# A change to a kernel

A Trainium2 kernel in raw Bass. Each change is traced through the code before it is run; then its result is given, and at the end why.

## The inputs

From the reference program:

~~~python
D_MODEL = 2048
BATCH = 1
SEQ = 256
DEPTH = 1
DEC_BATCH = 8
DEC_SEQ = 8
PAST_LEN = 1024
PAGE_SIZE = 128
HEAD_DIM = 64
RW_WIDTH = D_MODEL // 2
RW_HEADS = RW_WIDTH // HEAD_DIM
AT_WIDTH = D_MODEL - RW_WIDTH
AT_HEADS = AT_WIDTH // HEAD_DIM
MIX_WIDTH = RW_WIDTH + AT_WIDTH
DECAY_LORA = 64
ICLR_LORA = 64
GATE_LORA = 128
GN_EPS = 64e-5
IDX_HEADS = 16
IDX_DIM = 64
TOPK_MAX = 256
Q_BLOCK = 128
N_BUCKETS = 32
MAX_DISTANCE = 128
MEM_TOKENS = 256
X_HEADS = 4
X_HEAD_DIM = 128
X_WIDTH = X_HEADS * X_HEAD_DIM
N_GROUPS = 4
EXPERTS_PER_GROUP = 8
N_EXPERTS = N_GROUPS * EXPERTS_PER_GROUP
TOP_K_EXPERT = 2
D_EXPERT = 512
MOE_BLOCK = 64
NORM_EPS = 1e-6
RW_SPLITS = [RW_WIDTH, 2 * RW_WIDTH, 3 * RW_WIDTH, 3 * RW_WIDTH + DECAY_LORA, 3 * RW_WIDTH + DECAY_LORA + ICLR_LORA]
RW_PROJ = 3 * RW_WIDTH + DECAY_LORA + ICLR_LORA + GATE_LORA
AT_PROJ = 3 * AT_WIDTH + IDX_HEADS * IDX_DIM + IDX_DIM + IDX_HEADS
PROJ_WIDTH = RW_PROJ + AT_PROJ
~~~

The reference program's inputs, by name, type and shape:

~~~text
x_prompt: float32 [1, 256, 2048]
x_sample: float32 [8, 8, 2048]
mem_prompt: float32 [1, 256, 2048]
cache_k: float32 [1, 80, 128, 16, 64]
cache_v: float32 [1, 80, 128, 16, 64]
cache_idx_k: float32 [1, 80, 128, 64]
page_table: int32 [8, 8]
state_wkv: float32 [1, 8, 16, 64, 64]
state_shift: float32 [1, 8, 3328]
cache_mem_k: float32 [1, 8, 256, 4, 128]
cache_mem_v: float32 [1, 8, 256, 4, 128]
g_mix: float32 [1, 2048]
w_in: float32 [1, 2048, 7504]
mu_shift: float32 [1, 3328]
rw_w0: float32 [1, 1024]
rw_w2: float32 [1, 64, 1024]
rw_a0: float32 [1, 1024]
rw_a2: float32 [1, 64, 1024]
rw_g2: float32 [1, 128, 1024]
rw_kk: float32 [1, 1024]
rw_ka: float32 [1, 1024]
rw_rk: float32 [1, 16, 64]
rw_ln_g: float32 [1, 1024]
rw_ln_b: float32 [1, 1024]
w_out: float32 [1, 2048, 2048]
g_cross: float32 [1, 2048]
g_mem: float32 [1, 2048]
w_cq: float32 [1, 2048, 512]
w_ck: float32 [1, 2048, 512]
w_cv: float32 [1, 2048, 512]
w_co: float32 [1, 512, 2048]
g_ffn: float32 [1, 2048]
w_rg: float32 [1, 2048, 4]
b_rg: float32 [1, 4]
w_re: float32 [1, 2048, 32]
b_re: float32 [1, 32]
w_e1: float32 [1, 32, 2048, 512]
w_e3: float32 [1, 32, 2048, 512]
w_e2: float32 [1, 32, 512, 2048]
rel_bias: float32 [32, 16]
g_final: float32 [2048]
~~~

## The kernel

This version passes the check below. Parts that the changes do not touch are left out, as marked.

~~~python
import math
from contextlib import ExitStack
import numpy as np
import concourse.bass as bass
from concourse import mybir
F32 = mybir.dt.float32
I32 = mybir.dt.int32
ALU = mybir.AluOpType
ACT = mybir.ActivationFunctionType
AXX = mybir.AxisListType.X
P = 128
D = 2048
KT = D // P
SP_, SS = 256, 64
TOK = SP_ + SS
DB, T = 8, 8
TILES = [(0, 128), (128, 128), (256, 64)]
HD = 64
NH = 16
# ... lines 20 to 26 left out
CH = 512
# ... lines 28 to 33 left out
EPS = 1e-6
SLOTS = 64
RING = 6
# ... lines 37 to 41 left out
PRM = {}
# ... lines 43 to 103 left out
CONSTS, CW = consts()
# ... lines 105 to 108 left out
def view(flat, at, *dims, rows=P):
    letters = "abcdef"[:len(dims)]
    z = flat[0:rows, at:at + math.prod(dims)]
    return z.rearrange(f"p ({' '.join(letters)}) -> p {' '.join(letters)}", **dict(zip(letters[1:], dims[1:]))) if len(dims) > 1 else z
def build(nc, I, O, C):
    st = ExitStack()
    with st:
        def keep(name, shape, dt=F32):
            return st.enter_context(nc.sbuf_tensor(name, shape, dt))
        sems = Semaphores(nc, st)
        sem, pool_dma_sem = sems.new, sems.of_pool_dma
        bank = [st.enter_context(nc.psum_tensor(f"bank{i}", [P, 512], F32)) for i in range(8)]
        cm = keep("cm", [P, CONSTS["c_main"].shape[1]])
        cw = lambda n: cm[:, CW[n][0]:CW[n][0] + CW[n][1]]
        prm = keep("prm", [P, 2, P])
        pcol = lambda n: prm[:, PRM[n][0] // P, PRM[n][0] % P:PRM[n][0] % P + PRM[n][1]]
# ... lines 125 to 131 stand in the diff
        ao_d = nc.dram_tensor("ao_d", (P, HP, TOK), F32, kind="Internal").ap()
        mkv_d = nc.dram_tensor("mkv_d", (2, P, 2, XW), F32, kind="Internal").ap()
        with ExitStack() as work_scope:
            work = work_scope.enter_context(nc.sbuf_tensor("work", [P, 16384], F32))
            wf = work[:, :]
# ... lines 137 to 143 stand in the diff
                     "pti": al("pti", [1, DB * NPG], I32), "nms": al("nms", [SS, KEYS]), "aos": al("aos", [P, HP, SS]), "ss": al("ss", [P, DB, RWT]), **A}
                S["ht"] = al("ht", [P, KT, TOK])
                wproj = al("w", [P, 2, KT, PCH])
                S.update(vtp=view(xf, 0, 2, AT), aop=view(xf, 2048, HP, SP_), ikw=view(xf, 5632, 3, 80), fa=view(wf, 0, ATT, TOK), ik2=view(wf, 10560, TOK),
                         iqs=view(wf, 10880, DB, HP, 2, T), wts=view(wf, 11904, 576), nm=view(wf, 12480, 2, SP_))
# ... lines 149 to 193 stand in the diff
    def lasting(self, name):
# ... lines 195 to 207 stand in the diff
    def step(ins):
        n[0] += 1
        ins.then_inc(sem, 1)
# ... lines 211 to 247 stand in the diff
                                gain[:, 4 * q:4 * q + 4].unsqueeze(2).to_broadcast([P, 4, m]), ALU.mult).then_inc(tpr, 1)
    def pe(e):
        for t, m in enumerate(sizes):
            e.wait_ge(hrm, t + 1)
            for q in range(KT // 4):
                g = 4 * t + q
                if g >= 2:
                    e.wait_ge(tpr, g - 1)
# ... lines 256 to 261 left out
PCH = 256
IQ0, K0, V0, Q0 = 1, 9, 17, 25
FILL_SELECT, FILL_PROMPT, FILL_PROMPT0 = KT * (ATT - K0), 112, 16
class Projection:
    def __init__(self, sems, bank, w, ht, fa, fr, win):
        self.bank, self.w, self.ht, self.win = bank, w, ht, win
        self.s_w = [sems.lasting("win0_in"), sems.lasting("win1_in")]
        self.made, self.taken = sems.lasting("f_made"), sems.lasting("f_taken")
# ... lines 270 to 272 left out
        self.dst = [fa[:80, 32, :]] + [fa[:, i, :] for i in at_tiles[1:]] + [fr[:, i, :] for i in range(RWT)]
# ... lines 274 to 290 left out
        for _ in range(count):
# ... lines 292 to 304 left out
    def take(self, a, upto):
        while self.act_at < min(upto, self.n):
            n = self.act_at
            a.wait_ge(self.made, n + 1)
# ... lines 309 to 315 stand in the diff
    junk, bk, rv = frf[:, 0:D], frf[0:32, D:D + REV], frf[0:NH, 0:REV]
    with ExitStack() as tmp:
        al = lambda n, s, d=F32: tmp.enter_context(nc.sbuf_tensor(n, s, d))
        stats = al("stats", [P, 4, 3])
# ... lines 320 to 323 left out
    s_c, s_x, s_prin = sem("consts_in"), [sem(f"x_in{t}") for t in range(3)], (pool_dma_sem("params_in_pool"), sem("params_in_act"))
# ... lines 325 to 328 left out
    act_n, dve_n, pe_n, (tpr, nt) = norm_to_features(
        ph, "mix", x, [m for _, m in TILES], gain, ht, lambda e, t: e.wait_ge(s_x[t], 16), (6, 7), (junk, stats))
# ... lines 331 to 369 left out
        def _(g):
            load_params(g, by_pool, s_prin[0])
            g.wait_ge(s_prin[0], 16 * len(by_pool))
        @block.scalar
        def _(a):
            load_params(a, by_act, s_prin[1])
            act_n(a)
            for i in range(3):
                pj.take(a, i + 1)
                a.wait_ge(rv_made, i + 1)
                a.activation(rv[:, 512 * i:512 * i + 512], bank[5][:NH, :], ACT.Copy).then_inc(rv_read, 1)
            pj.take(a, K0)
        @block.vector
        def _(v):
            for g, r in enumerate(PRM_GROUPS):
                v.wait_ge(s_prt, 2)
                v.tensor_copy(prm[:, g, 0:r], bank[5][:, g * P:g * P + r]).then_inc(s_prm, 1)
            v.wait_ge(s_prm, 2)
            dve_n(v)
            v.wait_ge(ss_turned, 2)
            v.tensor_copy(ss[:, :, :], bank[4][:, 0:208].rearrange("p (b c) -> p b c", b=DB)).then_inc(ss_done, 1)
# ... lines 391 to 414 left out
LORA = {"w2a2": 0, "g2": 1024, "heads": 2048}
MEMX, MEMW, MEMT = 3200, (7296, 0), 11392
def load_recurrent_constants(sp, I, C, S):
    wf, s_lora = S["wf"], S["s_lora"]
    sp.dma_start(view(wf, LORA["w2a2"], NH * HD, rows=64), I["rw_w2"][0]).then_inc(s_lora, 16)
    sp.dma_start(wf[64:P, LORA["w2a2"]:LORA["w2a2"] + NH * HD], I["rw_a2"][0]).then_inc(s_lora, 16)
    sp.dma_start(view(wf, LORA["heads"], CONSTS["c_heads"].shape[1]), C["c_heads"]).then_inc(s_lora, 16)
    sp.dma_start(view(wf, MEMX, 2, D), I["mem_prompt"][0].rearrange("(t p) d -> p t d", p=P)).then_inc(S["s_memx"], 16)
    sp.dma_start(view(wf, LORA["g2"], NH * HD), I["rw_g2"][0]).then_inc(s_lora, 16)
def load_memory_weights(sp, I, S, c):
    dst = view((S["wf"], S["xf"])[c % 2], MEMW[c % 2], KT, PCH)
# ... lines 426 to 432 stand in the diff
        al = lambda n, s, d=F32: tmp.enter_context(nc.sbuf_tensor(n, s, d))
        nr = al("nr", [NH, TOK])
        mst = al("mst", [P, 8])
    w2a2, g2, heads = view(wf, LORA["w2a2"], NH * HD), view(wf, LORA["g2"], NH * HD), view(wf, LORA["heads"], CONSTS["c_heads"].shape[1])
    mx, mw, mt = view(wf, MEMX, 2, D), [view((wf, R["xf"])[i], MEMW[i], KT, PCH) for i in range(2)], view(wf, MEMT, KT, MEM)
# ... lines 438 to 445 stand in the diff
    squashed, sq_ready, bp_ready, le_ready, bon_done, r_free = [sem(n) for n in (
# ... lines 447 to 449 left out
    rr, kk, vv = fr[:, 0:8, :], fr[:, 8:16, :], fr[:, 16:24, :]
    bc = lambda name, n=8: pcol(name)[:, 0:n].unsqueeze(2).to_broadcast([P, n, TOK])
    with nc.Block() as block:
        @block.sync
        def _(sp):
            load_memory_weights(sp, I, R, 1)
            for c in (2, 3):
                sp.wait_ge(mem_made, 2 * c - 2)
                load_memory_weights(sp, I, R, c)
            for i, n in enumerate(("mk_p", "mv_p")):
                sp.wait_ge(mem_taken, 4 * i + 4)
# ... lines 461 to 467 stand in the diff
            v.memset(eps, EPS).then_inc(mem_eps, 1)
            d(v.tensor_tensor(t4, kk, bc("rw_kk"), ALU.mult))
            v.tensor_tensor(t3, t4, t4, ALU.mult).then_inc(sq_ready, 1)
# ... lines 471 to 473 left out
            for j in range(HP):
                v.wait_ge(nb_made, j + 1)
                v.tensor_tensor(t4[:, j, :], t4[:, j, :], bank[4 + j % 2][:, 0:TOK], ALU.mult).then_inc(nb_read, 1)
# ... lines 477 to 553 left out
        def _(e):
# ... lines 555 to 578 left out
            for kind in ("decay", "iclr", "norm", "bonus", "gate"):
# ... lines 580 to 600 left out
                for j in range(8):
                    c = slice(j * P, (j + 1) * P)
                    lhs, rhs = {"decay": (w2a2[0:64, c], fr[0:64, 24, :]), "iclr": (w2a2[64:P, c], fr[64:P, 24, :]),
                                "bonus": (cw("bones"), t5[:, j, :]),
                                "gate": (g2[:, c], fr[:, 25, :])}[kind]
# ... lines 606 to 608 left out
                    n += 1
# ... lines 610 to 616 stand in the diff
    with ExitStack() as tmp:
# ... lines 618 to 620 left out
    wf, xf = R["wf"], R["xf"]
    mts, nns, qys = view(wf, 0, 2, 4, 8, HD), view(wf, 4096, 2, 4, 8, HD), view(wf, 8192, 2, 2, 4, P)
# ... lines 623 to 633 left out
    akv_made, x_begun, xm_made, x_added = sem("akv_made"), sem("x_begun"), sem("xm_made"), sem("x_added")
    sq_made, sq_read, bv_spread, w_spread = sem("sq_made"), sem("sq_read"), sem("bv_spread"), sem("w_spread")
    map_made, map_read, add_read, qy_read = sem("map_made"), sem("map_read"), sem("add_read"), sem("qy_read")
    qy_made, add_made = sem("qy_made"), sem("add_made")
# ... lines 638 to 644 stand in the diff
    MAPB, ADDB = (2, 3), (4, 5)
# ... lines 646 to 650 left out
    EXPORTS = [(hg, b) for hg in range(2) for b in list(range(DB)) + [None]]
# ... lines 652 to 680 left out
    with nc.Block() as block:
        @block.sync
        def _(sp):
            n = 0
            sp.wait_ge(ends_ready, 2)
            for hg in range(2):
                for b in range(DB):
                    if n >= 2:
# ... lines 689 to 694 stand in the diff
            def send(gi, places):
                for place in places:
                    for part, cg, c in parts(gi, place):
                        if part != "export":
                            continue
                        hg, b = EXPORTS[n[0]]
                        n[0] += 1
                        g.wait_ge(so_read, n[0])
                        dst = (O["wkv_p"][0, 0] if b is None else O["wkv_s"][0, b])[8 * hg:8 * hg + 8]
                        g.dma_start(dst.rearrange("h i j -> i h j"), so[:, (n[0] - 1) % 2, :, :].rearrange("i a (p j) -> i (a p) j", p=2)).then_inc(so_out[(n[0] - 1) % 2], 16)
            for k, f0, gi, hg, ti, t0, m, q, hp in quads():
# ... lines 706 to 718 left out
                for dst, col in ((bx, 1), (vx, 3)):
                    for p_ in range(2):
# ... lines 721 to 728 stand in the diff
            n = [0]
            def chain(gi, place):
                for part, cg, c in parts(gi, place):
                    if part == "export":
                        a.wait_ge(so_turned, n[0] + 1)
                        if n[0] >= 2:
                            a.wait_ge(so_out[n[0] % 2], 16 * (n[0] // 2))
                        a.activation(so[:, n[0] % 2, :, :], bank[CHB][:HD, :].rearrange("i (a x) -> i a x", a=4), ACT.Copy).then_inc(so_read, 1)
# ... lines 737 to 772 left out
        def _(v):
# ... lines 774 to 814 left out
            for k, f0, gi, hg, ti, t0, m, q, hp in quads():
# ... lines 816 to 838 left out
                for it in range(nit):
# ... lines 840 to 843 left out
                    v.wait_ge(x_added, 4 * k + it + 1)
                ne = E if ti < 2 else 8
                em = cw("em4" if ti < 2 else "em8").unsqueeze(2).to_broadcast([P, ne, HD])
                for h in range(4):
                    v.tensor_tensor(wx[:, h, 0:ne, :], xx[:, h, HD:P].unsqueeze(1).to_broadcast([P, ne, HD]), em, ALU.mult).then_inc(w_spread, 1)
                for place in places(ti, q, 5):
                    chain(gi, place)
                nf = 2 if ti == 2 else 1
                for f in range(f0, f0 + nf):
                    v.wait_ge(add_made, f + 1)
                    for i in range(2):
                        ins = v.tensor_copy(taken(nns, f, ti, i), bank[ADDB[i]][:, :].rearrange("p (a b j) -> p a b j", a=(8 if ti == 2 else 2), j=HD))
# ... lines 856 to 1051 left out
def mix_product(e, out, fr, w, k, t, start, stop):
    t0, m = TILES[t]
    if t < 2:
        return e.matmul(out[:, :], fr[:, k, t0:t0 + m], w, start=start, stop=stop)
    for a_ in range(2):
# ... lines 1057 to 1068 stand in the diff
    bc = lambda name: pcol(name)[:, 0:8].unsqueeze(2).to_broadcast([P, 8, TOK])
    with nc.Block() as block:
        @block.sync
        def _(sp):
            sp.dma_start(heads[:, :], C["c_heads"]).then_inc(s_c, 16)
            sp.dma_start(fr[:, 8:16, :], ao_d).then_inc(s_ao, 16)
            for c in range(2):
                src = I["w_out"][0].rearrange("(kt p) n -> p kt n", p=P)[:, :, CH * c:CH * c + CH]
                sp.dma_start(w[:, c, KT // 2:, :], src[:, KT // 2:, :]).then_inc(R["s_whigh"][c], 16)
            for t, (t0, m) in enumerate(TILES):
                src = I["x_prompt"][0] if t < 2 else I["x_sample"].rearrange("b t d -> (b t) d")
                sp.dma_start(R["x1"][:m, t, :], src[t0 % SP_:t0 % SP_ + m, :]).then_inc(R["s_x1"], 16)
# ... lines 1081 to 1087 stand in the diff
            def attention_half(count):
                for _ in range(count):
# ... lines 1090 to 1094 left out
                    if k == KT // 2:
                        e.wait_ge(R["s_whigh"][c], 16)
# ... lines 1097 to 1117 left out
        def _(a):
            for n in range(8):
                a.wait_ge(s_made, n + 1)
                a.activation(t2[:, n, :], bank[4 + n % 3][:, 0:TOK], ACT.Copy, scale=-1.0 / HD).then_inc(s_read, 1)
            a.wait_ge(fdone, 1)
            a.wait_ge(s_made, 9)
            a.activation(nr[:, :], bank[4][0:NH, 0:TOK], ACT.Sqrt, scale=1.0 / HD, bias=epsb[0:NH, 0:1]).then_inc(s_read, 1)
        @block.vector
        def _(v):
# ... lines 1127 to 1133 left out
            v.reciprocal(nr[:, :], nr[:, :]).then_inc(sq, 1)
# ... lines 1135 to 1138 left out
            d(v.tensor_tensor(t3, t3, bc("rw_ln_b"), ALU.add))
# ... lines 1140 to 1146 stand in the diff
    kit = frf[:, 2048:3072].rearrange("p (i s) -> p i s", i=2)
    srl = frf[:, 3072:4096]
    ktok = S["aop"][:, :, :].rearrange("p h q -> p (h q)").rearrange("p (i c) -> p i c", i=2)
    with ExitStack() as tmp:
# ... lines 1151 to 1171 left out
    with nc.Block() as block:
        @block.sync
        def _(sp):
# ... lines 1175 to 1186 left out
            for t, (t0, m) in enumerate(TILES):
                for i, n in enumerate("kv"):
                    sp.wait_ge(kt_read, 4 * t + 2 * i + 2)
                    o_ = (O[n + "_p"][0, 0].rearrange("s h d -> s (h d)") if t < 2 else O[n + "_s"][0].rearrange("b s h d -> (b s) (h d)"))
                    src = ktok[:m, t % 2, :] if n == "k" else vtp[:, t, :] if t < 2 else vts[:, :]
                    sp.dma_start(o_[t0 % SP_:t0 % SP_ + m, :], src).then_inc(s_kv[t], 16)
# ... lines 1193 to 1198 stand in the diff
                if b >= 2:
                    g.wait_ge(kit_made, 2 * (b - 1))
                g.tensor_copy(kd[:, b % 2, :, :, :], ki[:, b, :, :].unsqueeze(2).to_broadcast([P, NPG, 2, HD])).then_inc(kd_done, 1)
# ... lines 1202 to 1355 left out
    src = sc if r == 0 else wk[:rows, (r - 1) % 2, 0:nk]
# ... lines 1357 to 1359 left out
def top_mask(v, d, sc, m8, gt, eq, cum, ones, need, topk, out, rows):
# ... lines 1361 to 1368 left out
    d(v.tensor_tensor(gt, gt, eq, ALU.add))
# ... lines 1370 to 1376 stand in the diff
        sm = al("sm", [P, 3, 2, 2])
    bp, lg, pt = view(S["wf"], 12992, 2, 2, SP_), view(S["wf"], 14016, 2, 2, SP_), view(S["wf"], 15040, 2, 4, P)
    s_bp = [sem("bias_in0"), sem("bias_in1")]
    bm_done, qk_made, lg_done, mx_done, ex_done, rc_done = [sem("p_" + n) for n in ("bm", "qk", "logits", "max", "exp", "recip")]
    nrm, pt_made, pt_read, o_made, o_read, qkn_done = [sem("p_" + n) for n in ("norm", "turned", "taken", "o", "o_read", "sample_qk_kept")]
# ... lines 1382 to 1394 left out
    with nc.Block() as block:
        @block.sync
        def _(sp):
            sp.wait_ge(S["s_rv"], 16 * (3 + DB))
            for n, (qt, hp) in enumerate(units):
                nk = P * (qt + 1)
                if n >= 2:
                    sp.wait_ge(lg_done, 2 * (n - 1))
                src = tp_d[2 * hp:2 * hp + 2, :, P * (1 - qt):P * (1 - qt) + nk].rearrange("h p s -> p h s")
                sp.dma_start(bp[:, n % 2, :, 0:nk], src).then_inc(s_bp[n % 2], 16)
                pj.load(sp, pj.free_chunks(ATT + (FILL_PROMPT0 + 2 * max(0, n - 1) * fill) // KT))
# ... lines 1406 to 1411 stand in the diff
                nk = P * (qt + 1)
                g.wait_ge(s_bp[n % 2], 16 * (n // 2 + 1))
                g.tensor_tensor(bp[:, n % 2, :, 0:nk], bp[:, n % 2, :, 0:nk], nm[:, qt, 0:nk].unsqueeze(1).to_broadcast([P, 2, nk]), ALU.add).then_inc(bm_done, 1)
                if n:
                    normalize(g, n - 1)
            normalize(g, len(units) - 1)
# ... lines 1418 to 1450 left out
        def _(a):
            for n, (qt, hp) in enumerate(units):
                nk = P * (qt + 1)
                a.wait_ge(mx_done, n + 1)
                for p_ in range(2):
                    a.activation(lg[:, n % 2, p_, 0:nk], lg[:, n % 2, p_, 0:nk], ACT.Exp, bias=sm[:, 0, n % 2, p_:p_ + 1],
                                 accum_out=sm[:, 1, n % 2, p_:p_ + 1]).then_inc(ex_done, 1)
                if n:
                    take(a, n - 1)
                pj.take(a, ATT + (FILL_PROMPT0 + 2 * n * fill) // KT)
            take(a, len(units) - 1)
            pj.take(a, ATT + FILL_PROMPT // KT)
# ... lines 1463 to 1480 left out
def load_page(sp, I, pti, dst, src, i):
    page = sp.value_load(pti[0:1, i:i + 1], min_val=0, max_val=I["cache_k"].shape[1] - 1)
# ... lines 1483 to 1489 stand in the diff
        al = lambda n, s, d=F32: tmp.enter_context(nc.sbuf_tensor(n, s, d))
# ... lines 1491 to 1521 left out
    with nc.Block() as block:
        @block.sync
        def _(sp):
# ... lines 1525 to 1545 left out
            dst = O["shift_s"][0].rearrange("b (c p) -> (b c) p", p=P)
            for g in range(2):
# ... lines 1548 to 1553 stand in the diff
        def _(g):
            g.wait_ge(S["s_aop"], 16)
            for m in range(DB * NPG // 2):
                if m >= VPN // 2:
                    g.wait_ge(o_pair, m - VPN // 2 + 1)
                for n in range(2):
                    load_page(g, I, pti, vp[:, 2 * (m % (VPN // 2)) + n, :], cv, 2 * m + n).then_inc(s_v[m % (VPN // 2)], 16)
# ... lines 1561 to 1681 left out
        def _(v):
# ... lines 1683 to 1710 left out
            for b in range(DB):
# ... lines 1712 to 1727 left out
                v.tensor_scalar(lg[:, :], lg[:, :], sm[:, 2:3], None, ALU.mult).then_inc(nrm, 1)
# ... lines 1729 to 1735 stand in the diff
        xn = al("xn", [P, 3, D])
        stats = al("stats2", [P, 10])
        ht = al("ht2", [P, KT, TOK])
        sh = al("sh", [SS, CH // 2])
    w = view(S["wf"], 0, 2, KT, CH)
    eps, ssq, root, rstd = stats[:, 0:1], stats[:, 1:4], stats[:, 4:7], stats[:, 7:10]
    s_mkv, s_w = sem("mkv_in"), [sem("wmix0_in"), sem("wmix1_in")]
    t_made, t_read, x_added = sem("mix_tiles"), sem("mix_read"), sem("x1_added")
# ... lines 1744 to 1747 left out
    with nc.Block() as block:
        @block.sync
        def _(sp):
            for i, dst in enumerate((mk, mv)):
                sp.dma_start(dst[:, :, :], mkv_d[i]).then_inc(s_mkv, 16)
            for c in (2, 3):
                sp.wait_ge(t_made, 3 * c - 3)
                sp.dma_start(w[:, c % 2, :, :], kt(I["w_out"][0])[:, :, CH * c:CH * c + CH]).then_inc(s_w[c % 2], 16)
            sp.wait_ge(t_made, 9)
            sp.dma_start(w[:, 0, :, :], kt(I["w_cq"][0])).then_inc(s_w[0], 16)
            for b in range(4):
# ... lines 1759 to 1764 stand in the diff
                a.wait_ge(mt_made, i + 1)
                a.activation(mkt[:, 2 * i:2 * i + 2, :], bank[4 + i][:, :].rearrange("p (h s) -> p h s", h=2), ACT.Copy).then_inc(mt_read, 1)
            a.wait_ge(n_eps, 1)
            for t, (t0, m) in enumerate(TILES):
                a.wait_ge(x_added, 10 + t)
                a.activation(xn[:m, t, :], x1[:m, t, :], ACT.Square, accum_out=ssq[:m, t:t + 1]).then_inc(n_ssq, 1)
                a.wait_ge(n_ssq, t + 1)
                a.activation(root[:m, t:t + 1], ssq[:m, t:t + 1], ACT.Sqrt, scale=1.0 / D, bias=eps[:m, :]).then_inc(n_root, 1)
                a.wait_ge(n_rstd, t + 1)
                a.activation(xn[:m, t, :], x1[:m, t, :], ACT.Copy, scale=rstd[:m, t:t + 1]).then_inc(n_scaled, 1)
            for j in range(XH):
                a.wait_ge(t_made, 12 + j + 1)
                a.activation(qt_[:, j, :], bank[j][:, 0:TOK], ACT.Copy).then_inc(t_read, 1)
# ... lines 1778 to 1811 left out
        def _(e):
# ... lines 1813 to 1852 left out
            for j in range(XH):
                for k in range(KT):
# ... lines 1855 to 1861 stand in the diff
        al = lambda n, s, d=F32: tmp.enter_context(nc.sbuf_tensor(n, s, d))
# ... lines 1863 to 1868 left out
    s_w, s_k, s_v = S["s_wco"], S["s_ck"], sem("cvv_in")
    qk_made, lg_done, mx_done, ex_done, rc_done, nrm = [sem("c_" + n) for n in ("qk", "logits", "max", "exp", "recip", "norm")]
    pt_made, pt_read, o_made, o_read = [sem("c_" + n) for n in ("turned", "taken", "o", "o_read")]
    kt_made, kt_read, qx_zero, qx_ready, x_made, x_added = [sem("c_" + n) for n in ("k_turned", "k_taken", "q_zero", "q_spread", "x_made", "x_added")]
# ... lines 1873 to 1879 left out
    with nc.Block() as block:
        @block.sync
        def _(sp):
# ... lines 1883 to 1888 stand in the diff
                a.dma_start(cvv[:, b, :, :], cvd[b]).then_inc(s_v, 16)
            def exponent(n):
                a.wait_ge(mx_done, n + 1)
                for j in range(nh(UN[n])):
                    a.activation(lg[:, n, j, :], lg[:, n, j, :], ACT.Exp, bias=sm[:, n, 0, j:j + 1], accum_out=sm[:, n, 1, j:j + 1]).then_inc(ex_done, 1)
# ... lines 1894 to 2008 left out
        def _(v):
# ... lines 2010 to 2042 left out
# ... lines 2043 to 2049 stand in the diff
        stats = al("stats3", [P, 4, 3])
# ... lines 2051 to 2073 left out
    an, dn, pn, turned = norm_to_features(ph, "ffn", x1, [m for _, m in TILES], gx, ht, lambda e, t: None, (6, 7), (junk, stats), out=hn, by_row=True)
    ones = cmw(cmo, "ones")
    with nc.Block() as block:
        @block.sync
        def _(sp):
            sp.dma_start(gx[:, :], I["g_ffn"][0].rearrange("(p k) -> p k", p=P)).then_inc(s_gx, 16)
            sp.dma_start(cmo[:, :], S["c_moe"]).then_inc(s_in, 16)
            sp.dma_start(wr[:, :, 0:NG], I["w_rg"][0].rearrange("(p kt) n -> p kt n", p=P)).then_inc(s_in, 16)
            sp.dma_start(wr[:, :, NG:], I["w_re"][0].rearrange("(p kt) n -> p kt n", p=P)).then_inc(s_in, 16)
            sp.dma_start(x1[SS:P, 2, 0:D // 2], x1[0:SS, 2, D // 2:]).then_inc(s_half, 16)
            sp.dma_start(br[:, 0:NG], I["b_rg"][0].partition_broadcast(P)).then_inc(s_in, 16)
            sp.dma_start(br[:, NG:], I["b_re"][0].partition_broadcast(P)).then_inc(s_in, 16)
            for u in range(RING):
# ... lines 2087 to 2092 stand in the diff
        def _(a):
            an(a)
            a.wait_ge(subs, 1)
            a.activation(xg[:, :, :], xg[:, :, :], ACT.Exp).then_inc(exps, 1)
            a.wait_ge(subs, 2)
            a.activation(ex[:, :, :], ex[:, :, :], ACT.Exp).then_inc(exps, 1)
        @block.tensor
        def _(e):
            pn(e)
            e.wait_ge(*turned)
            e.wait_ge(s_in, 80)
            for t, (t0, m) in enumerate(TILES):
                for k in range(KT):
                    ins = e.matmul(bank[t][:m, 0:NG + NE], ht[:, k, t0:t0 + m], wr[:, k, :], start=(k == 0), stop=(k == KT - 1))
                ins.then_inc(r_made, 1)
            e.wait_ge(sel_done, 1)
            for t in range(3):
                for j in range(t + 1):
                    e.matmul(bank[3][:, NE * t:NE * t + NE], ones if j < t else cmw(cmo, "upto"), gt[:, j, :], start=(j == 0), stop=(j == t))
            for j in range(3):
                ins = e.matmul(bank[3][:, NE * 3:NE * 4], ones, gt[:, j, :], start=(j == 0), stop=(j == 2))
            ins.then_inc(rk_made, 1)
# ... lines 2115 to 2160 left out
def load_expert_unit(sp, I, S, p, u, ahead=0):
    w, s_w = S["w"], S["s_w"]
    for a_ in range(2):
# ... lines 2164 to 2168 left out
        if u < 8:
            src = weights.rearrange("(g a) (p kt) n -> g p a kt n", a=2, p=P)
            src = src[0:1] if isinstance(p, int) else src[bass.DynSlice(p, 1)]
            src = src[:, :, a_, 4 * (u % 4):4 * (u % 4) + 4, :].squeeze(0)
            dst = w[:, u % RING, a_, :].rearrange("p (k n) -> p k n", k=4)
        else:
            src = weights.rearrange("(g a) (f p) n -> g p a f n", a=2, p=P)
            src = src[0:1] if isinstance(p, int) else src[bass.DynSlice(p, 1)]
            src = src[:, :, a_, u - 8, :].squeeze(0)
# ... lines 2178 to 2184 stand in the diff
    QS = 4 * SLOTS
    with ExitStack() as tmp:
        al = lambda n, z: tmp.enter_context(nc.sbuf_tensor(n, z, F32))
        ys, oh, og = al("ys", [P, D])[:, :], al("oh", [P, 3, QS])[:, :, :], al("og", [P, 3, QS])[:, :, :]
# ... lines 2189 to 2204 left out
    with nc.Block() as block:
# ... lines 2206 to 2301 left out
        def _(e):
# ... lines 2303 to 2383 left out
                        e.wait_ge(sc_read, NO * g + NO)
# ... lines 2385 to 2391 stand in the diff
        junk = al("junk4", [P, D])
        st_ = al("stats4", [P, 4, 3])
        swap = al("swap", [P, 1])
        gf = al("gf", [P, D])
        gh = al("gh", [P, D // 2])
    s_g, sq, sw, ms, rt, rc, fo, s_o = [sem("f_" + n) for n in ("gain_in", "squares", "swapped", "mean", "root", "recip", "out", "stored")]
    H = D // 2
    width = (D, D, H)
    with nc.Block() as block:
        @block.sync
        def _(sp):
            sp.dma_start(gf[:, :], I["g_final"].partition_broadcast(P)).then_inc(s_g, 16)
            for i in range(2):
                sp.dma_start(gh[SS * i:SS * i + SS, :], I["g_final"][H * i:H * i + H].partition_broadcast(SS)).then_inc(s_g, 16)
            for t in range(2):
                sp.wait_ge(fo, t + 1)
                sp.dma_start(O["y_p"][0, P * t:P * t + P, :], x1[:, t, :]).then_inc(s_o, 16)
            sp.wait_ge(fo, 3)
            ys_ = O["y_s"].rearrange("b t d -> (b t) d")
            for i in range(2):
                sp.dma_start(ys_[:, H * i:H * i + H], x1[SS * i:SS * i + SS, 2, 0:H]).then_inc(s_o, 16)
            sp.wait_ge(s_o, 64)
        @block.scalar
        def _(a):
            for t in range(3):
# ... lines 2417 to 2438 stand in the diff
                xs = x1[:, t, 0:width[t]]
                v.scalar_tensor_tensor(xs, xs, st_[:, 3, t:t + 1], gf[:, :] if t < 2 else gh[:, :], ALU.mult, ALU.mult).then_inc(fo, 1)
# ... lines 2441 to 2462 left out
    for name, shape in _OUTS:
# ... lines 2464 to 2467 left out
~~~

## The check

Each version is built for the chip and then run in the instruction-level simulator with its race detector on. The run must end, and the outputs must be finite and agree with the reference within bounds. A version can fail by a data race, a semaphore race, a deadlock, NaN or inf, wrong values, a read of memory that it has not written, or a refusal by the build. The simulator fills memory that was never written with NaN and refuses most reads of bytes that still belong to an earlier tile. The race detector takes semaphore waits and drains, with what follows from them, as order. Queue order serves between TensorE's matmuls and transposes, except in the row-tile case below; on another engine it does not order a compute instruction's write after an earlier compute instruction's read, whatever the distance. It also counts as data races, when nothing orders them, two engines on one PSUM bank and 32-partition quadrant, reads included; two matmuls from different row tiles of one tiling mode into one bank and quadrant; and two Pool instructions in which different Q7 cores both read or both write the same 16 partitions, the cores being counted from each operand's start partition. A wait on an engine's compute instruction covers its earlier compute instructions. Most reads of SBUF or PSUM bytes last written under another tensor's name are refused, padding included.

## Change 1, to the kernel above

~~~diff
--- before.py
+++ after.py
@@ -125,7 +125,7 @@
         fr = keep("fr", [P, RWT, TOK])
         x1 = keep("x1", [P, 3, D])
         xf = x1[:, :, :].rearrange("p t d -> p (t d)")
-        ph = (nc, pool_dma_sem, sem, bank, cm, cw, pcol, prm, fr)
+        ph = (nc, pool_dma_sem, sem, bank, cm, cw, pcol, prm, fr, sems.retire)
         rev_d = nc.dram_tensor("rev_d", (NH, REV), F32, kind="Internal").ap()
         tp_d = nc.dram_tensor("tp_d", (NH, P, 3 * P), F32, kind="Internal").ap()
         bs_d = nc.dram_tensor("bs_d", (NH, T, KEYS), F32, kind="Internal").ap()
@@ -137,7 +137,7 @@
             A = {"xf": xf, "wf": wf, "x1": x1, "s_rv": sems.lasting("bias_rows_out"), "s_aop": sems.lasting("prompt_attention_out"),
                  "s_lora": sems.lasting("lora_in"), "s_memx": sems.lasting("mem_in"), "s_wm": [sems.lasting(f"wmem{i}_in") for i in range(2)],
                  "s_wlow": [sems.lasting(f"wmix{i}_low_in") for i in range(2)], "s_whigh": [sems.lasting(f"wmix{i}_high_in") for i in range(2)],
-                 "s_x1": sems.lasting("x1_in"), "s_wco": sems.lasting("wco_in"), "s_ck": [sems.lasting(f"ckk_in{i}") for i in range(4)]}
+                 "s_x1": sems.lasting("x1_in"), "s_mkv": sems.lasting("mem_out"), "s_so": [sems.of_pool_dma(f"so_out{i}") for i in range(2)], "s_wco": sems.lasting("wco_in"), "s_ck": [sems.lasting(f"ckk_in{i}") for i in range(4)]}
             with ExitStack() as tmp:
                 al = lambda n, s, d=F32: tmp.enter_context(nc.sbuf_tensor(n, s, d))
                 S = {"vts": al("vts", [SS, AT]), "cd": al("cd", [P, CONSTS["c_dsa"].shape[1]]), "qn": al("qn", [P, HP, SS]), "kn": al("kn", [P, HP, SS]),
@@ -149,45 +149,46 @@
                 S["ki"] = fr[:, 13:, :].rearrange("p n c -> p (n c)")[:, 0:DB * NPG * HD].rearrange("p (b n d) -> p b n d", b=DB, n=NPG)
                 pj = Projection(sems, bank, wproj, S["ht"], S["fa"], fr, I["w_in"][0].rearrange("(kt p) n -> p kt n", p=P))
                 project(ph, I, C, pj, rev_d, tp_d, bs_d, S)
-                sems.clear()
+                sems.next_stage()
                 dsa_select(ph, I, O, pj, rev_d, tp_d, bs_d, S)
-                sems.clear()
+                sems.next_stage()
                 dsa_prompt(ph, I, O, pj, tp_d, ao_d, S)
-                sems.clear()
+                sems.next_stage()
                 sample_attention(ph, I, O, C, pj, bs_d, ao_d, S)
-                sems.clear()
+                sems.next_stage()
             with ExitStack() as tmp:
                 al = lambda n, s, d=F32: tmp.enter_context(nc.sbuf_tensor(n, s, d))
                 R = {"t": [al(f"t{i}", [P, HP, TOK])[:, :, :] for i in range(1, 7)] + [al("ar", [P, 2, HP, TOK])], **A}
                 R["al"] = al
                 rwkv_prepare(ph, I, O, C, mkv_d, R)
-                sems.clear()
+                sems.next_stage()
                 rwkv_core(ph, I, O, R)
-                sems.clear()
+                sems.next_stage()
                 rwkv_finish(ph, I, O, C, ao_d, R)
-                sems.clear()
+                sems.next_stage()
             with ExitStack() as tmp:
                 al = lambda n, s, d=F32: tmp.enter_context(nc.sbuf_tensor(n, s, d))
                 S = {"mk": al("mk", [P, 2, XW]), "mv": al("mv", [P, 2, XW]), "mkt": al("mkt", [P, XH, MEM]), "qt": al("qt", [P, XH, TOK]),
                      "ckk": al("ckk", [P, 4, 2, XW]), **A}
                 mix_out(ph, I, O, mkv_d, S)
-                sems.clear()
+                sems.next_stage()
                 cross(ph, I, O, S)
-                sems.clear()
+                sems.next_stage()
         with ExitStack() as tmp:
             al = lambda n, s, d=F32: tmp.enter_context(nc.sbuf_tensor(n, s, d))
             S = {"x1": x1, "hn": al("hn", [P, 3, D]), "cmo": al("cmo", [P, CONSTS["c_moe"].shape[1]]), "c_moe": C["c_moe"],
                  "gates": al("gates", [P, 3, NE]), "slot": al("slot", [P, 3, NE]), "rounds": al("rounds", [P, 1], I32),
                  "gx": al("gx", [P, KT]), "w": al("wexp", [P, RING, 2, 4 * DE]), "s_w": [sems.lasting(f"wexp_in{i}") for i in range(RING)]}
             route(ph, I, S)
-            sems.clear()
+            sems.next_stage()
             experts(ph, I, S)
-            sems.clear()
+            sems.next_stage()
             finish(ph, I, O, S)
 class Semaphores:
     def __init__(self, nc, kept):
         self.kept = kept
         self.nc, self.live, self.stack = nc, [], ExitStack()
+        self.past, self.past_stack = [], ExitStack()
     def new(self, name):
         self.live.append(self.stack.enter_context(self.nc.semaphore(name)))
         return self.live[-1]
@@ -195,13 +196,13 @@
         return self.kept.enter_context(self.nc.semaphore(name))
     def of_pool_dma(self, name):
         return self.kept.enter_context(self.nc.semaphore(name))
-    def clear(self):
-        with self.nc.Block() as block:
-            @block.sync
-            def _(sp):
-                for s in self.live:
-                    sp.sem_clear(s)
-        self.stack.close()
+    def retire(self, eng):
+        for z in self.past:
+            eng.sem_clear(z)
+        self.past = []
+    def next_stage(self):
+        (self.kept.push if self.past else lambda z: z.close())(self.past_stack.pop_all())
+        self.past, self.past_stack = self.live, self.stack
         self.live, self.stack = [], ExitStack()
 def chain_of(eng, sem):
     n = [0]
@@ -211,37 +212,36 @@
         eng.wait_ge(sem, n[0])
     return step
 def norm_to_features(ph, tag, x, sizes, gain, ht, wait_x, tb, scratch, out=None, by_row=False):
-    nc, pool_dma_sem, sem, bank, cm, cw, pcol, prm, fr = ph
+    nc, pool_dma_sem, sem, bank, cm, cw, pcol, prm, fr, retire = ph
     junk, stats = scratch
     out = x if out is None else out
-    ssq, msq, rtd, rst, hrm, tpm, tpr = [sem(f"{tag}_{n}") for n in
-                                         ("squares", "mean", "root", "recip", "scaled", "turned", "taken")]
+    ssq, eps_set, rtd, rst, hrm, tpm, tpr = [sem(f"{tag}_{n}") for n in
+                                             ("squares", "eps", "root", "recip", "scaled", "turned", "taken")]
     n = len(sizes)
+    eps = stats[:, 1, 0:1]
     def act(a):
         for t, m in enumerate(sizes):
             wait_x(a, t)
-            if t:
-                a.wait_ge(ssq, t)
             a.activation(junk[:m, :], x[:m, t, :], ACT.Square, accum_out=stats[:m, 0, t:t + 1]).then_inc(ssq, 1)
-        for t, m in enumerate(sizes):
-            a.wait_ge(msq, t + 1)
-            a.activation(stats[:m, 2, t:t + 1], stats[:m, 1, t:t + 1], ACT.Sqrt).then_inc(rtd, 1)
-        for t, m in enumerate(sizes):
-            a.wait_ge(rst, t + 1)
-            if by_row:
-                a.activation(out[:m, t, :].rearrange("m (k p) -> m k p", p=P), x[:m, t, :].rearrange("m (p k) -> m k p", p=P),
-                             ACT.Copy, scale=stats[:m, 3, t:t + 1]).then_inc(hrm, 1)
-            else:
-                a.activation(out[:m, t, :], x[:m, t, :], ACT.Copy, scale=stats[:m, 3, t:t + 1]).then_inc(hrm, 1)
+            a.wait_ge(ssq, t + 1)
+            a.wait_ge(eps_set, 1)
+            a.activation(stats[:m, 2, t:t + 1], stats[:m, 0, t:t + 1], ACT.Sqrt, scale=1.0 / D, bias=eps[:m, :]).then_inc(rtd, 1)
     def dve(v):
-        for t, m in enumerate(sizes):
-            v.wait_ge(ssq, t + 1)
-            v.tensor_scalar(stats[:m, 1, t:t + 1], stats[:m, 0, t:t + 1], 1.0 / D, EPS, ALU.mult, ALU.add).then_inc(msq, 1)
-        for t, m in enumerate(sizes):
+        v.memset(eps, EPS).then_inc(eps_set, 1)
+        def scale(t):
+            m = sizes[t]
             v.wait_ge(rtd, t + 1)
             v.reciprocal(stats[:m, 3, t:t + 1], stats[:m, 2, t:t + 1]).then_inc(rst, 1)
+            v.wait_ge(rst, t + 1)
+            src, dst = x[:m, t, :], out[:m, t, :]
+            if by_row:
+                src, dst = src.rearrange("m (p k) -> m k p", p=P), dst.rearrange("m (k p) -> m k p", p=P)
+            v.tensor_scalar(dst, src, stats[:m, 3, t:t + 1], None, ALU.mult).then_inc(hrm, 1)
+        scale(0)
         for t, m in enumerate(sizes):
             for q in range(KT // 4):
+                if q == 2 and t + 1 < n:
+                    scale(t + 1)
                 v.wait_ge(tpm, 4 * t + q + 1)
                 v.tensor_tensor(ht[:, 4 * q:4 * q + 4, 128 * t:128 * t + m],
                                 bank[tb[q % 2]][:, 0:4 * m].rearrange("p (a m) -> p a m", a=4),
@@ -309,7 +309,7 @@
             a.activation(self.dst[n], self.bank[self.bank_no[n]][:self.width[n], 0:TOK], ACT.Copy).then_inc(self.taken, 1)
             self.act_at += 1
 def project(ph, I, C, pj, rev_d, tp_d, bs_d, S):
-    nc, pool_dma_sem, sem, bank, cm, cw, pcol, prm, fr = ph
+    nc, pool_dma_sem, sem, bank, cm, cw, pcol, prm, fr, retire = ph
     ht, ss, cd, pti, ki, ci = S["ht"], S["ss"], S["cd"], S["pti"], S["ki"], I["cache_idx_k"][0]
     frf = fr[:, :, :].rearrange("p n c -> p (n c)")
     x = view(S["wf"], 0, 3, D)
@@ -426,7 +426,7 @@
     src = I[("w_ck", "w_cv")[c // 2]][0].rearrange("(kt p) n -> p kt n", p=P)[:, :, PCH * (c % 2):PCH * (c % 2) + PCH]
     sp.dma_start(dst, src).then_inc(S["s_wm"][c % 2], 16)
 def rwkv_prepare(ph, I, O, C, mkv_d, R):
-    nc, pool_dma_sem, sem, bank, cm, cw, pcol, prm, fr = ph
+    nc, pool_dma_sem, sem, bank, cm, cw, pcol, prm, fr, retire = ph
     t1, t2, t3, t4, t5, t6, ar = R["t"]
     wf, s_lora, s_memx, s_wm = R["wf"], R["s_lora"], R["s_memx"], R["s_wm"]
     with ExitStack() as tmp:
@@ -438,8 +438,9 @@
     mkv = view(R["xf"], 4096, 2, 2, XW)
     junk = t6.rearrange("p a b -> p (a b)")[:, 0:D]
     eps, ssq, root, rstd = mst[:, 0:1], mst[:, 1:3], mst[:, 3:5], mst[:, 5:7]
-    mem_turned, mem_kept, mem_made, mem_taken, mem_ssq, mem_root, mem_rstd, mem_eps, s_mkv = [sem("mem_" + n) for n in (
-        "turned", "turned_kept", "tile_made", "tile_taken", "squares", "root", "recip", "eps", "out")]
+    mem_turned, mem_kept, mem_made, mem_taken, mem_ssq, mem_root, mem_rstd, mem_eps = [sem("mem_" + n) for n in (
+        "turned", "turned_kept", "tile_made", "tile_taken", "squares", "root", "recip", "eps")]
+    s_mkv = R["s_mkv"]
     hs = HeadSums(heads)
     ns_made, nr_root, nr_ready, nb_made, nb_read = [sem(n) for n in ("norm_sums", "norm_root", "norm_recip", "norm_spread", "norm_spread_read")]
     dch = sem("prep_dve_chain")
@@ -461,7 +462,7 @@
                 sp.dma_start(mkv_d[i], mkv[:, i, :, :]).then_inc(s_mkv, 16)
                 for t in range(2):
                     sp.dma_start(O[n][0, 0].rearrange("s h d -> s (h d)")[P * t:P * t + P, :], mkv[:, i, t, :]).then_inc(s_mkv, 16)
-            sp.wait_ge(s_mkv, 96)
+            retire(sp)
         @block.vector
         def _(v):
             d = chain_of(v, dch)
@@ -610,7 +611,7 @@
                     memory({"decay": 0, "iclr": 2, "bonus": 1, "gate": 1}[kind])
             memory(KT * 8 - at[0])
 def rwkv_core(ph, I, O, R):
-    nc, pool_dma_sem, sem, bank, cm, cw, pcol, prm, fr = ph
+    nc, pool_dma_sem, sem, bank, cm, cw, pcol, prm, fr, retire = ph
     t1, t2, t3, t4, t5, t6, ar = R["t"]
     yt = t3
     kk, vv = fr[:, 8:16, :], fr[:, 16:24, :]
@@ -638,7 +639,7 @@
     st_ready, ser_made, y_read, si_turned = sem("state_ready"), sem("step_made"), sem("y_read"), sem("si_turned")
     si_in = [sem("si_in0"), sem("si_in1")]
     so_turned, so_read = sem("so_turned"), sem("so_read")
-    so_out = [pool_dma_sem(f"so_out{i}") for i in range(2)]
+    so_out = R["s_so"]
     cch = sem("core_dve_chain")
     nit = 4
     E = 4
@@ -689,6 +690,7 @@
                         sp.wait_ge(si_turned, n - 1)
                     sp.dma_start(si[:, n % 2, :, :], I["state_wkv"][0, b, 8 * hg:8 * hg + 8].rearrange("h i j -> i h j")).then_inc(si_in[n % 2], 16)
                     n += 1
+            retire(sp)
         @block.gpsimd
         def _(g):
             n = [0]
@@ -721,8 +723,6 @@
                         g.tensor_tensor(dst[:, p_, 0:E, :], tm[:, p_, col, :].unsqueeze(1).to_broadcast([P, E, P]), em, ALU.mult).then_inc(bv_spread, 1)
                 send(gi, range(8 * q, 8 * q + 8))
             send(NGR, range(16))
-            for i in range(2):
-                g.wait_ge(so_out[i], 16 * (len(EXPORTS) // 2))
         @block.scalar
         def _(a):
             ns = 0
@@ -1057,12 +1057,12 @@
         ins = e.matmul(out[SS * a_:SS * a_ + SS, 0:CH // 2], fr[:, k, SP_:], w[:, CH // 2 * a_:CH // 2 * (a_ + 1)], start=start, stop=stop)
     return ins
 def rwkv_finish(ph, I, O, C, ao_d, R):
-    nc, pool_dma_sem, sem, bank, cm, cw, pcol, prm, fr = ph
+    nc, pool_dma_sem, sem, bank, cm, cw, pcol, prm, fr, retire = ph
     t1, t2, t3, t4, t5, t6, ar = R["t"]
     s_made, s_read, sq, fch, fdone = sem("gn_sums"), sem("gn_read"), sem("gn_squares"), sem("gn_chain"), sem("gn_sqrt")
     s_c, s_ao, nb_made, nb_read = sem("gn_consts_in"), sem("attention_in"), sem("gn_spread"), sem("gn_spread_read")
     epsb = R["al"]("gneps", [P, 1])
-    heads = view(t6.rearrange("p a b -> p (a b)"), 0, CONSTS["c_heads"].shape[1])
+    heads = view(t4.rearrange("p a b -> p (a b)"), 0, CONSTS["c_heads"].shape[1])
     w = view(R["wf"], 0, 2, KT, CH)
     hs = HeadSums(heads)
     nr = R["al"]("gnroot", [NH, TOK])
@@ -1081,7 +1081,13 @@
             for c in range(2):
                 src = I["w_out"][0].rearrange("(kt p) n -> p kt n", p=P)[:, :, CH * c:CH * c + CH]
                 sp.dma_start(w[:, c, 0:KT // 2, :], src[:, 0:KT // 2, :]).then_inc(R["s_wlow"][c], 16)
+            retire(sp)
+            sp.wait_ge(R["s_mkv"], 96)
             sp.wait_ge(s_ao, 16)
+        @block.gpsimd
+        def _(g):
+            for z in R["s_so"]:
+                g.wait_ge(z, 16 * (DB + 1))
         @block.tensor
         def _(e):
             at = [0]
@@ -1140,7 +1146,7 @@
             d(v.tensor_tensor(t3, t3, t5, ALU.add))
             d(v.tensor_tensor(fr[:, 0:8, :], fr[:, 0:8, :], t3, ALU.mult))
 def dsa_select(ph, I, O, pj, rev_d, tp_d, bs_d, S):
-    nc, pool_dma_sem, sem, bank, cm, cw, pcol, prm, fr = ph
+    nc, pool_dma_sem, sem, bank, cm, cw, pcol, prm, fr, retire = ph
     fa, ik2, vtp, vts, ikw, nm, cd, iqs, wts, ki, nms = [S[n] for n in ("fa", "ik2", "vtp", "vts", "ikw", "nm", "cd", "iqs", "wts", "ki", "nms")]
     frf = fr[:, 0:13, :].rearrange("p n c -> p (n c)")
     kd = frf[:, 0:2048].rearrange("p (i n a d) -> p i n a d", i=2, n=NPG, a=2)
@@ -1193,6 +1199,7 @@
             pj.load(sp, 19)
             for t in range(3):
                 sp.wait_ge(s_kv[t], 48)
+            retire(sp)
         @block.gpsimd
         def _(g):
             for b in range(DB):
@@ -1370,7 +1377,7 @@
     if out is not None:
         d(v.tensor_scalar(out, gt, -1.0, -NEG, ALU.add, ALU.mult))
 def dsa_prompt(ph, I, O, pj, tp_d, ao_d, S):
-    nc, pool_dma_sem, sem, bank, cm, cw, pcol, prm, fr = ph
+    nc, pool_dma_sem, sem, bank, cm, cw, pcol, prm, fr, retire = ph
     fa, vt, nm, ao = S["fa"], S["vtp"], S["nm"], S["aop"]
     with ExitStack() as tmp:
         al = lambda n, s, d=F32: tmp.enter_context(nc.sbuf_tensor(n, s, d))
@@ -1406,6 +1413,7 @@
             pj.load(sp, pj.free_chunks(ATT + FILL_PROMPT // KT))
             sp.wait_ge(o_read, len(units))
             sp.dma_start(ao_d[:, :, 0:SP_], ao[:, :, :]).then_inc(S["s_aop"], 16)
+            retire(sp)
         @block.gpsimd
         def _(g):
             for n, (qt, hp) in enumerate(units):
@@ -1483,7 +1491,7 @@
     return sp.dma_start(dst, src[bass.DynSlice(page, 1), :, :].squeeze(0))
 KEY_COLS = [(0, 512), (512, 1024), (1024, KEYS)]
 def sample_attention(ph, I, O, C, pj, bs_d, ao_d, S):
-    nc, pool_dma_sem, sem, bank, cm, cw, pcol, prm, fr = ph
+    nc, pool_dma_sem, sem, bank, cm, cw, pcol, prm, fr, retire = ph
     vts, cd, qn, kn, pti, nms, ao, ss = [S[n] for n in ("vts", "cd", "qn", "kn", "pti", "nms", "aos", "ss")]
     VPN = 6
     with ExitStack() as tmp:
@@ -1548,6 +1556,7 @@
                 sp.dma_start(dst[104 * g:104 * g + 104, :], shw[:, 1 + g, :]).then_inc(s_sho, 16)
             sp.wait_ge(o_read, 4 * DB)
             sp.dma_start(ao_d[:, :, SP_:], ao[:, :, :]).then_inc(s_ao, 16)
+            retire(sp)
             sp.wait_ge(s_ao, 16)
             sp.wait_ge(s_sho, 48)
         @block.gpsimd
@@ -1729,7 +1738,7 @@
                 for g in SHIFTS.get(b, ()):
                     shift(g)
 def mix_out(ph, I, O, mkv_d, S):
-    nc, pool_dma_sem, sem, bank, cm, cw, pcol, prm, fr = ph
+    nc, pool_dma_sem, sem, bank, cm, cw, pcol, prm, fr, retire = ph
     x1, mk, mv, mkt, qt_, ckk = S["x1"], S["mk"], S["mv"], S["mkt"], S["qt"], S["ckk"]
     with ExitStack() as tmp:
         al = lambda n, s, d=F32: tmp.enter_context(nc.sbuf_tensor(n, s, d))
@@ -1759,6 +1768,7 @@
                 sp.dma_start(ckk[:, b, :, :], ckd[b]).then_inc(S["s_ck"][b], 16)
             sp.wait_ge(t_made, 12)
             sp.dma_start(view(S["wf"], 8192, XH, D), I["w_co"][0].rearrange("(h p) n -> p h n", p=P)).then_inc(S["s_wco"], 16)
+            retire(sp)
         @block.scalar
         def _(a):
             for i in range(2):
@@ -1855,7 +1865,7 @@
                     ins = e.matmul(bank[j][:, 0:TOK], w[:, 0, k, P * j:P * j + P], ht[:, k, :], start=(k == 0), stop=(k == KT - 1))
                 ins.then_inc(t_made, 1)
 def cross(ph, I, O, S):
-    nc, pool_dma_sem, sem, bank, cm, cw, pcol, prm, fr = ph
+    nc, pool_dma_sem, sem, bank, cm, cw, pcol, prm, fr, retire = ph
     x1, mk, mv, mkt, qt_, ckk = S["x1"], S["mk"], S["mv"], S["mkt"], S["qt"], S["ckk"]
     cvv, wco = view(S["wf"], 0, 4, 2, XW), view(S["wf"], 8192, XH, D)
     with ExitStack() as tmp:
@@ -1883,6 +1893,7 @@
             for b in range(4, DB):
                 sp.wait_ge(kt_made, 2 * (b - 3))
                 sp.dma_start(ckk[:, b % 4, :, :], ckd[b]).then_inc(s_k[b % 4], 16)
+            retire(sp)
         @block.scalar
         def _(a):
             for b in range(4):
@@ -2043,7 +2054,7 @@
             add(1)
             add(2)
 def route(ph, I, S):
-    nc, pool_dma_sem, sem, bank, cm, cw, pcol, prm, fr = ph
+    nc, pool_dma_sem, sem, bank, cm, cw, pcol, prm, fr, retire = ph
     x1, hn, cmo, gates, slot, rounds = S["x1"], S["hn"], S["cmo"], S["gates"], S["slot"], S["rounds"]
     with ExitStack() as tmp:
         al = lambda n, s, d=F32: tmp.enter_context(nc.sbuf_tensor(n, s, d))
@@ -2087,6 +2098,7 @@
                 load_expert_unit(sp, I, S, 0, u)
             sp.wait_ge(*turned)
             sp.dma_start(hn[SS:P, 2, :], hn[0:SS, 2, :]).then_inc(s_twin, 16)
+            retire(sp)
             sp.wait_ge(s_half, 16)
             sp.wait_ge(s_twin, 16)
         @block.scalar
@@ -2178,7 +2190,7 @@
             dst = w[:, u % RING, a_, :]
         sp.dma_start(dst, src).then_inc(s_w[u % RING], 16)
 def experts(ph, I, S):
-    nc, pool_dma_sem, sem, bank, cm, cw, pcol, prm, fr = ph
+    nc, pool_dma_sem, sem, bank, cm, cw, pcol, prm, fr, retire = ph
     x1, hn, cmo, gates, slot, rounds = S["x1"], S["hn"], S["cmo"], S["gates"], S["slot"], S["rounds"]
     w, s_w = S["w"], S["s_w"]
     flat = fr[:, :, :].rearrange("p a b -> p (a b)")
@@ -2385,7 +2397,7 @@
             e.sem_inc(w_used, RING)
             quads(e, number_of_rounds(e), step)
 def finish(ph, I, O, S):
-    nc, pool_dma_sem, sem, bank, cm, cw, pcol, prm, fr = ph
+    nc, pool_dma_sem, sem, bank, cm, cw, pcol, prm, fr, retire = ph
     x1 = S["x1"]
     with ExitStack() as tmp:
         al = lambda n, s, d=F32: tmp.enter_context(nc.sbuf_tensor(n, s, d))
@@ -2417,22 +2429,22 @@
                 if t:
                     a.wait_ge(sq, t)
                 a.activation(junk[:, 0:width[t]], x1[:, t, 0:width[t]], ACT.Square, accum_out=st_[:, 0, t:t + 1]).then_inc(sq, 1)
-            for t in range(3):
-                a.wait_ge(ms, t + 1)
-                a.activation(st_[:, 2, t:t + 1], st_[:, 1, t:t + 1], ACT.Sqrt).then_inc(rt, 1)
+                a.wait_ge(sq, t + 1)
+                a.wait_ge(ms, 1)
+                if t == 2:
+                    a.wait_ge(sw, 3)
+                a.activation(st_[:, 2, t:t + 1], st_[:, 0, t:t + 1], ACT.Sqrt, scale=1.0 / D, bias=st_[:, 1, 0:1]).then_inc(rt, 1)
         @block.vector
         def _(v):
+            v.memset(st_[:, 1, 0:1], EPS).then_inc(ms, 1)
+            v.wait_ge(s_g, 48)
             for t in range(3):
-                v.wait_ge(sq, t + 1)
                 if t == 2:
+                    v.wait_ge(sq, 3)
                     v.tensor_copy(swap[0:SS, :], st_[SS:P, 0, 2:3]).then_inc(sw, 1)
                     v.tensor_copy(swap[SS:P, :], st_[0:SS, 0, 2:3]).then_inc(sw, 1)
                     v.wait_ge(sw, 2)
                     v.tensor_tensor(st_[:, 0, 2:3], st_[:, 0, 2:3], swap[:, :], ALU.add).then_inc(sw, 1)
-                    v.wait_ge(sw, 3)
-                v.tensor_scalar(st_[:, 1, t:t + 1], st_[:, 0, t:t + 1], 1.0 / D, EPS, ALU.mult, ALU.add).then_inc(ms, 1)
-            v.wait_ge(s_g, 48)
-            for t in range(3):
                 v.wait_ge(rt, t + 1)
                 v.reciprocal(st_[:, 3, t:t + 1], st_[:, 2, t:t + 1]).then_inc(rc, 1)
                 v.wait_ge(rc, t + 1)
~~~

### Trace

1. The diff, hunk by hunk.
 - `ph` gains `sems.retire`; every unpack gains a name.
 - `A` gains lasting `s_mkv` and `s_so`.
 - `sems.clear()` becomes `sems.next_stage()`; class `Semaphores` gains `past`, `past_stack` and `retire`.
 - `norm_to_features`: eps is memset into `stats[:, 1, 0:1]`, Sqrt takes scale and bias, and the row scaling moves from ScalarE to VectorE.
 - `rwkv_prepare`: `s_mkv` becomes lasting; its final `wait_ge(s_mkv, 96)` is replaced by `retire(sp)`.
 - `rwkv_core`: `so_out = R["s_so"]`; the final Pool waits go; `retire(sp)` is added.
 - `rwkv_finish`: `heads` moves from t6 to t4; `retire`, the `s_mkv` wait and a Pool block with the `s_so` waits are added.
 - `dsa_select`, `dsa_prompt`, `sample_attention`, `mix_out`, `cross` and `route` gain `retire(sp)`; `experts` and `finish` only unpack it.
 - `finish`: the same eps/Sqrt fusion.

2. Can `retire` clear a semaphore still in use? While stage N+1 is built, `self.past` is stage N's list. The clears run on sync inside stage N+1's Block, after stage N's Block, the same side of that boundary as the old clear Block. Handles return to the allocator only at the `next_stage()` that ends N+1, so N+2 reuses them after another Block boundary. The two DMA groups no longer awaited in their own stage, `s_mkv` and `so_out`, are lasting and are not in `live`. The clears close.

3. What if a stage never retires? `experts` has no `retire`, so after it `past` still holds route's semaphores and `self.kept.push(self.past_stack.pop_all())` keeps them allocated: no dirty reuse. `project` begins with an empty list and closes an empty stack. `x_added` in core and again in mix_out are two stages apart, and core's stack is closed after finish. Closed.

4. `norm_to_features`, t = 0: ScalarE squares into `stats[:,0,0]`, waits `ssq` 1 and `eps_set` 1, and runs Sqrt into `stats[:,2,0]`. VectorE waits `rtd` 1, takes the reciprocal, waits `rst` 1 (a semaphore between the [P,1] write and its use as a pointer scalar, one of the cures that the Trainium skill's VectorE page gives for a stale read), then scales and increments `hrm`. The junk rewrite at t = 1 follows the `ssq` 1 wait.
 The in-place write of x follows the Square read through `rtd`. Sqrt(ssq/D + EPS) is the same formula as before.

5. Can the interleaving deadlock? VectorE in t = 0 at q = 2 calls `scale(1)`, needing `rtd` 2; ScalarE reaches that with no wait on `hrm` or `tpr`. TensorE at g = 2 needs `tpr` 1, raised at q = 0. For t = 1, g = 4 needs `hrm` 2, which was given at t = 0, q = 2. For t = 2, g = 8 needs `hrm` 3, given during t = 1. No cycle.
 By-row: source `m (p k) -> m k p` and destination `m (k p) -> m k p` are the old element mapping, now both on a VectorE tensor_scalar with SBUF operands. Legal.

6. `finish`: `ms` 1 follows the memset. For t = 2, VectorE waits `sq` 3, the swap raises `sw` to 3, and ScalarE's third Sqrt waits `sw` 3. VectorE reaches the swap after `rt` 2, which ScalarE gives before needing anything for tile 2. x1 tile t is overwritten only after `rt` t+1, hence after the Square read. Closed.

7. `so_out` counts: `EXPORTS` has 2 × 9 = 18 entries, alternating two semaphores, 9 each. `16 * (DB + 1)` is 144, correct. In core, `a.wait_ge(so_out[n[0] % 2], 16 * (n[0] // 2))` still starts from zero, since nothing else uses `s_so`. The last two stores are no longer awaited in core. Where `so` lies is in lines left out (618 to 633), so whether `gneps`, `gnroot` or another finish write lands on it cannot be settled. The move of `heads` to t4 has unseen neighbours (1127 to 1133) too.

8. Who reads the bytes behind the removed `sp.wait_ge(s_mkv, 96)`? In prepare, sync issues, for i = 0 and 1, `sp.dma_start(mkv_d[i], mkv[:, i, :, :])` and two stores of `mkv[:, i, t, :]`: six DMAs, 6 × 16 = 96. Their source is `mkv = view(R["xf"], 4096, 2, 2, XW)`: XW = 512, so 2 × 2 × 512 = 2048 columns, xf columns 4096 to 6143, all 128 partitions. `xf` is `x1` flattened with D = 2048, so these bytes are exactly `x1[:, 2, :]`.

9. Who next writes `x1[:, 2, :]`? In finish, sync runs `sp.dma_start(R["x1"][:m, t, :], src[...])` for t = 0, 1, 2. At t = 2, m = 64, this writes `x1[0:64, 2, 0:2048]`, over the mkv source of all six stores in partitions 0 to 63. The new `sp.wait_ge(R["s_mkv"], 96)` comes after these loads, after the `w_out` low halves and after `retire(sp)`. Whether core also writes that part of xf (`wf, xf = R["wf"], R["xf"]`) is in lines left out; it would only bring the conflict forward.

10. Does anything else order the stores before the load? The only wait on `s_mkv` in prepare was the removed one. `s_mkv` was local there, so unchanged core lines cannot name it, and the added lines in core only retire. In finish the sole wait on it stands after the load. Both sides are issued from sync, but the Trainium skill's DMA page says that issuing engine and queue do not order one DMA's access against another's across the 16 engines; the completion semaphore is the order.
 Could the Block boundary stand in for it? The kernel itself carries explicit cross-Block waits for this shape: `g.wait_ge(S["s_aop"], 16)` in `sample_attention` precedes the page loads although the store was issued in `dsa_prompt`. The stores, which sync issued, need not be finished at the end of prepare's Block, since no engine waited on them. The printed code does not show what a Block's exit does, so a small doubt remains.

11. Is mkv_d safe? `mix_out` reads it after finish's `s_mkv` 96 wait, inside the earlier Block. That path closes; only the SBUF source was left exposed.

12. Weighing: norms, finish, counts and clears close. The open fault is a write after read on `x1[0:64, 2, :]`: stores issued in prepare against the `x_sample` load in finish, with the `s_mkv` wait issued after the load. It is independent of timing, as the detector looks for an ordering. The `so` reuse stays unresolved. Forecast: a data race.

Verdict before the run: it fails with a data race (chance of passing: 14 in 100).

### Result

The version failed with a data race.

~~~text
RaceCondition: Single-core race (core 0)
WRITE(x1) without proper synchronization with prior op READ(x1) that updates mem_out to 16, but this WRITE only waited on mem_out >= 0. The prior op is SDMA packets on HWDGE queue of SP (qSPDynamicHW) engines 0,1,2,3,4,5,6,7,8,9,10,11,12,13,14,15 (#221 on engine 0).
Prior Instruction I-8022 :  SP DMACopy wait:S[mem_tile_taken]>=4 out=[dt.float32@mkv_d_set:[[1024, 128], [1, 1024]]] in=[dt.float32@x1_set+4096:[[6144, 128], [1, 1024]]] queue=qSPDynamicHW mode=Copy oob_is_err=True cce_op=AluOpType.bypass single_packet=False ant_dge_precooked=True  update:S[mem_out]+=16
Current Instruction I-9014 : DVE TensorTensor wait:S[x_added]>=4 out=[dt.float32@x1_set+4096:[[6144, 128], [1, 512]]] in=[dt.float32@work_set+15936:[[16384, 128], [0, 8], [1, 64]], dt.float32@cm_set+1156:[[1164, 128], [1, 8], [0, 64]]] op=AluOpType.mult  update:S[w_spread]++1
~~~

## Trying a fix

Steps 8 to 10 found this fault and left the earlier writer in core open. The message names it: I-8022 is a store reading `mkv` at xf 4096, and I-9014 is VectorE's first `wx` write there, after `x_added` 4, with `mem_out` awaited only to 0. A wait for 96 must precede that write.

~~~diff
--- before.py
+++ after.py
@@ -845,4 +845,5 @@
                 ne = E if ti < 2 else 8
                 em = cw("em4" if ti < 2 else "em8").unsqueeze(2).to_broadcast([P, ne, HD])
+                v.wait_ge(R["s_mkv"], 96)
                 for h in range(4):
                     v.tensor_tensor(wx[:, h, 0:ne, :], xx[:, h, HD:P].unsqueeze(1).to_broadcast([P, ne, HD]), em, ALU.mult).then_inc(w_spread, 1)
~~~

Six stores give 96, so the wait can be met, and all six finish reading before `wx` is written. Four heads of 8 × 64 columns from 4096 likely cover exactly the 2048 columns of `mkv`. VectorE's wait also precedes finish's `x1` loads through the Block boundary. The open risks are the deferred `so_out` stores, whose source is in left-out lines, and the move of `heads` to t4; a pass is more likely than not. Chance of passing: 73 in 100.

The patched version passed the check.

The pass confirms that the wait for 96 before the `wx` loop cures the fault; the patched version was not run on a chip. That `wx` covers exactly `mkv` was a guess at left-out lines, and its exact extent stays unproven. The deferral is kept; any overlap of the stores with work from the first `wx` write on is given up. The wait repeats in each quad, and finish's `s_mkv` wait is now redundant. The end of prepare's sync Block would also serve.

## Why change 1 failed

The deciding rule is in the Trainium skill's DMA page: the ordering that a kernel author has for a DMA, its reads of the source included, is the completion semaphore at its full count. Before the change the wait at the end of prepare gave that order to all of core; leaving the Block gives none.

On a chip an unfinished store would send recurrence data to `mkv_d` or the memory outputs; the code between makes that unlikely in time, but nothing prevents it (not run).

The trace in hindsight. Steps 8 to 10 decided it, but the pair was another one. Step 12 named "the `x_sample` load in finish", whereas the checker met the `wx` write in core first. In the patched version the wait in core comes before the named load.

Step 10 is false in "the added lines in core only retire": `so_out = R["s_so"]` is added there too, without effect on `s_mkv`.

The message settles step 10's doubt about the Block's exit. Step 7's doubts about `so` and t4, which the try's forecast kept as risks, rested on left-out lines; the patched version keeps both edits and passes, so the checker finds no fault there.

To carry over. When the wait on a DMA store is moved out of the stage that issued it, find the later writes, by any engine or DMA, to the store's SBUF source bytes under every view and every tensor's name, and the later accesses of its destination, and check that the moved wait is ordered before each.
